# A change to a kernel

A Trainium2 kernel in raw Bass. Each change is traced through the code before it is run; then its result is given, and at the end why.

## The inputs

From the reference program:

~~~python
D_MODEL = 1024
BATCH = 1
SEQ = 512
DEPTH = 1
DEC_BATCH = 8
DEC_SEQ = 1
PAST_LEN = 2048
PAGE_SIZE = 128
HEAD_DIM = 64
HEADS_A = 8
DILATED_CONFIGS = ((128, 1), (512, 4), (2048, 16))
WINDOW_A = 2048
HEADS_B = 8
KV_HEADS_B = 2
GROUP_B = HEADS_B // KV_HEADS_B
WINDOW_B = 128
BLOCK = 128
ROPE_THETA = 10000.0
NORM_EPS = 1e-6
NEG_INF = -1e30
SCALE = HEAD_DIM ** -0.5
WIDTH_A = HEADS_A * HEAD_DIM
WIDTH_B = HEADS_B * HEAD_DIM
KV_WIDTH_B = KV_HEADS_B * HEAD_DIM
IN_WIDTHS = (WIDTH_A, WIDTH_A, WIDTH_A, WIDTH_B, KV_WIDTH_B, KV_WIDTH_B, D_MODEL, D_MODEL)
D_IN = sum(IN_WIDTHS)
SPLIT_POINTS = tuple(int(v) for v in np.cumsum(IN_WIDTHS)[:-1])
N_KEYS = 128
N_EXPERTS = N_KEYS * N_KEYS
PEER_HEADS = 8
PEER_TOPK = 16
PEER_HALF = 128
PEER_QUERY_DIM = 2 * PEER_HALF
PEER_CHUNK = 128
kernel_name = 'hybrid_dilated_swa_peer_step'
_drawn_inputs = setup_inputs
def setup_inputs(seed: int = 0) -> dict:
    key = jax.random.key(seed)
    ks = jax.random.split(key, 20)
    def nrm(k, shape, scale):
        return jax.random.normal(k, shape, jnp.float32) * scale
    win_a = min(WINDOW_A, PAST_LEN)
    win_b = min(WINDOW_B, PAST_LEN)
    return {
        'x_prompt': nrm(ks[0], (BATCH, SEQ, D_MODEL), 1.0),
        'x_sample': nrm(ks[1], (DEC_BATCH, DEC_SEQ, D_MODEL), 1.0),
        'cache_a_k': nrm(ks[2], (DEPTH, DEC_BATCH, win_a, HEADS_A, HEAD_DIM), 1.0),
        'cache_a_v': nrm(ks[3], (DEPTH, DEC_BATCH, win_a, HEADS_A, HEAD_DIM), 1.0),
        'cache_b_k': nrm(ks[4], (DEPTH, DEC_BATCH, win_b, KV_HEADS_B, HEAD_DIM), 1.0),
        'cache_b_v': nrm(ks[5], (DEPTH, DEC_BATCH, win_b, KV_HEADS_B, HEAD_DIM), 1.0),
        'norm_mix': 1.0 + nrm(ks[6], (DEPTH, D_MODEL), 0.1),
        'w_in': nrm(ks[7], (DEPTH, D_MODEL, D_IN), D_MODEL ** -0.5),
        'w_branch_a': nrm(ks[8], (DEPTH, WIDTH_A, D_MODEL), WIDTH_A ** -0.5),
        'w_branch_b': nrm(ks[9], (DEPTH, WIDTH_B, D_MODEL), WIDTH_B ** -0.5),
        'w_out': nrm(ks[10], (DEPTH, D_MODEL, D_MODEL), D_MODEL ** -0.5),
        'sink_b': nrm(ks[11], (DEPTH, HEADS_B), 0.5),
        'norm_ffn': 1.0 + nrm(ks[12], (DEPTH, D_MODEL), 0.1),
        'w_peer_q': nrm(ks[13], (DEPTH, D_MODEL, PEER_HEADS * PEER_QUERY_DIM), D_MODEL ** -0.5),
        'peer_sub_keys': nrm(ks[14], (DEPTH, 2, N_KEYS, PEER_HALF), PEER_HALF ** -0.5),
        'peer_u': nrm(ks[15], (DEPTH, N_EXPERTS, D_MODEL), D_MODEL ** -0.5),
        'peer_v': nrm(ks[16], (DEPTH, N_EXPERTS, D_MODEL), 0.5),
        'norm_final': 1.0 + nrm(ks[17], (D_MODEL,), 0.1),
    }
def setup_inputs(seed=0):
    import zlib
    import numpy as np
    out = dict(_drawn_inputs(seed))
    spreads = {}
    factors = {'sink_b': 7.301}
    for name, (base, spread) in spreads.items():
        noise = np.random.default_rng([zlib.crc32(name.encode()), seed]).standard_normal(out[name].shape)
        drawn = base * np.exp(spread * noise) if base else spread * noise
        out[name] = __import__('jax').numpy.asarray(drawn.astype(out[name].dtype))
    for name, factor in factors.items():
        out[name] = (out[name] * factor).astype(out[name].dtype)
    return out
~~~

## The kernel

This version passes the check below. Parts that the changes do not touch are left out, as marked.

~~~python
import numpy as np
import concourse.bass as bass
from concourse import mybir
from contextlib import ExitStack
P = 128
D = 1024
KO = D // P
SEQ, DEC, PAST = 512, 8, 2048
TILES = SEQ // P
SAMPLE = TILES
ALL = TILES + 1
HD, HA, HB, KVB = 64, 8, 8, 2
NH = HA + HB
WA, WB, WK = HA * HD, HB * HD, KVB * HD
QA, KA, VA, QB, KB, VB = 0, WA, 2 * WA, 3 * WA, 3 * WA + WB, 3 * WA + WB + WK
ZW = 3 * WA + WB + 2 * WK
D_IN = ZW + 2 * D
SCALE = HD ** -0.5
NEG = -1e30
EPS = 1e-6
CHUNK = 512
NK, PH, TOPK = 128, 8, 16
SLOTS = PH * TOPK
RECTS = [(0, 1, 16), (1, 1, 8), (2, 2, 5), (4, 4, 3), (8, 8, 1)]
assert all(any(a0 <= a < a0 + na and b < nb for a0, na, nb in RECTS)
           for a in range(TOPK) for b in range(TOPK) if (a + 1) * (b + 1) <= TOPK)
RECTS_AT = [(a, na, nb, sum(m * n for _, m, n in RECTS[:i])) for i, (a, na, nb) in enumerate(RECTS)]
CAND = sum(m * n for _, m, n in RECTS)
LOW = -3e38
FAR = 96
QUAD = 4
GATES = 4 * ALL
SLOT0, LAG = 41, 12
UQ = (TILES * SLOTS + DEC) // QUAD
PROMPT_Q = TILES * SLOTS // QUAD
TILE_Q = SLOTS // QUAD
def head_at(t, h):
    return 34 + 3 * h if t == 0 else SLOT0 + 22 + 25 * (t - 1) + 3 * h
def layout():
    plan = [[] for _ in range(SLOT0 + UQ + LAG + 6)]
    def put(x, *piece):
        plan[x].append(piece)
    for q in range(UQ + LAG):
        put(SLOT0 + q, "quad", q)
    for i in range(TILES * NH):
        x = i if i < SLOT0 else SLOT0 + (i - SLOT0) // 2
        t, hd = divmod(i, NH)
        if hd == 0 and t == 0:
            put(x, "gate", 0)
            put(x, "gate", 1)
            put(x, "turned", 0)
            put(x, "gate", 2)
            put(x, "first", 0)
            put(x, "gate", 3)
        elif hd == 0:
            put(x, "turned", t)
            put(x, "post", t - 1)
            put(x, "first", t)
        put(x, "att", t, hd)
        if hd == NH - 1:
            put(x, "end", t)
        if i + 4 < GATES:
            put(x, "gate", i + 4)
        if i < DEC:
            put(x, "sample_qk", i)
        elif i == 8:
            put(x, "sample_soft")
        elif i == 9:
            put(x, "sample_norm")
        elif i == 10:
            put(x, "sample_turn")
        elif 11 <= i < 15:
            put(x, "sample_pv", 2 * (i - 11))
            put(x, "sample_pv", 2 * (i - 11) + 1)
        elif i == 15:
            put(x, "sample_own")
    put(SLOT0 + 12, "post", TILES - 1)
    for t, (a, b, c, d, e) in {0: (23, 25, 27, 29, 30), 1: (41, 42, 43, 43, 44), 2: (45, 46, 47, 47, 48),
                               SAMPLE: (49, 50, 51, 51, 52), 3: (54, 55, 56, 56, 57)}.items():
        put(a, "branches", t, 0)
        put(b, "branches", t, 1)
        put(c, "merged", t)
        put(d, "out", t, 0)
        put(e, "out", t, 1)
    for t in range(ALL):
        x = head_at(t, 0)
        put(x - 3, "square", t)
        put(x - 2, "norm", t)
        put(x - 1, "hidden", t)
        for h in range(PH):
            x = head_at(t, h)
            for lag, stage in ((0, "query"), (0, "query_out"), (1, "score"), (1, "score_out"), (2, "lists"), (3, "sums"), (4, "pick"),
                               (5, "weigh")):
                put(x + lag, stage, t, h)
    put(head_at(SAMPLE, PH - 1) + 6, "sample_turn_lists")
    for t in range(TILES):
        for i in range(3):
            put(SLOT0 + (t + 1) * TILE_Q + LAG + i, "finish", t, i)
    for i in range(3):
        put(SLOT0 + UQ + LAG + i, "finish", SAMPLE, i)
    return plan
PLAN = layout()
USES = {"gate": 1, "turned": 4, "post": 2, "sample_soft": 2, "sample_turn": 1, "branches": 2, "merged": 2, "out": 1,
        "hidden": 2, "query": 1, "score": 1, "sample_turn_lists": 2}
MISC = {}
for _pieces in PLAN:
    for _piece in _pieces:
        for _j in range(USES.get(_piece[0], 0)):
            MISC[_piece + (_j,)] = len(MISC)
MISC0 = 5
MIX_ORDER = {t: i for i, t in enumerate((0, 1, 2, SAMPLE, 3))}
EARLY = 72
def ring(slots, buffers):
    where, filled, before, last = [], [], [], {}
    for s in range(slots):
        b = buffers(s)
        where.append(b)
        before.append(last.get(b))
        filled.append(where.count(b))
        last[b] = s
    return where, filled, before
UR, VR = 4, 8
U_AT, U_FILL, U_OLD = ring(TILES * SLOTS + DEC, lambda s: (0, 1, 3)[s % 3] if s < EARLY else s % UR)
V_AT, V_FILL, V_OLD = ring(TILES * SLOTS + DEC, lambda s: s % VR)
def hybrid_step_kernel(nc, x_p, x_s, cak, cav, cbk, cbv, g_mix, w_in, w_a, w_b, w_o, sink, g_ffn, w_pq, subk,
                       pu, pv, g_fin, masks_d, rope_d, sbias_d, ident_d, iota_d,
                       y_p, y_s, akp, avp, bkp, bvp, aks, avs, bks, bvs):
    f32, u32 = mybir.dt.float32, mybir.dt.uint32
    ALU, ACT, AX = mybir.AluOpType, mybir.ActivationFunctionType, mybir.AxisListType
    q_scratch = nc.dram_tensor("q_scratch", (DEC, WA + WB), f32).ap()
    g_scratch = nc.dram_tensor("g_scratch", (DEC, 2 * D), f32).ap()
    hn_scratch = nc.dram_tensor("hn_scratch", (DEC, D), f32).ap()
    with ExitStack() as ctx:
        def sb(name, shape, dt=f32):
            return ctx.enter_context(nc.sbuf_tensor(name, shape, dt))
        KTW, KBTW = (WA // P) * SEQ, KVB * SEQ
        arena = sb("arena", [P, ALL * ZW + KTW + KBTW])
        GT = sb("GT", [P, ALL, 2 * D])
        WR = sb("WR", [P, 16 * D])
        XS = sb("XS", [P, KO * ALL * P])
        PP = sb("PP", [P, 2 * D])
        GF = sb("GF", [P, 2 * D])
        ident = sb("ident", [P, P])
        skT = sb("skT", [P, 2, NK])
        iota = sb("iota", [P, CAND])
        gmix = sb("gmix", [P, KO])
        nsink = sb("nsink", [P, HB])
        nsink_bh = sb("nsink_bh", [DEC * HB, 1])
        stats = sb("stats", [P, 96])
        e_all = sb("e_all", [P, 2, SLOTS], u32)
        gate_all = sb("gate_all", [P, 2, SLOTS])
        dots = sb("dots", [P, 16, QUAD])
        gelus = sb("gelus", [P, 16, QUAD])
        wq = sb("wq", [P, 16, QUAD])
        oTs = sb("oTs", [P, KO, DEC])
        idxT = sb("idxT", [P, DEC], u32)
        gateT = sb("gateT", [P, DEC])
        sdots = sb("sdots", [P, 2, DEC])
        WM = sb("WM", [P, DEC, DEC])
        eq = sb("eq", [P, TOPK, CAND])
        topif = sb("topif", [P, 2, 2, TOPK])
        cs = sb("cs", [P, 2, CAND])
        ce = sb("ce", [P, 2, CAND])
        best = sb("best", [P, 2, TOPK])
        bpos = sb("bpos", [P, 2, TOPK], u32)
        bposf = sb("bposf", [P, TOPK])
        gexp = sb("gexp", [P, 2, TOPK])
        Z = arena[:, 0:ALL * ZW].rearrange("p (t n) -> p t n", t=ALL)
        KT = arena[:, ALL * ZW:ALL * ZW + KTW].rearrange("p (c n) -> p c n", c=WA // P)
        KBT = arena[:, ALL * ZW + KTW:ALL * ZW + KTW + KBTW].rearrange("p (g n) -> p g n", g=KVB)
        xT = XS[:, :].rearrange("p (k n) -> p k n", k=KO)
        w_ring = [WR[:, i * KO * CHUNK:(i + 1) * KO * CHUNK].rearrange("p (k n) -> p k n", k=KO) for i in range(2)]
        qT = arena[:, SAMPLE * ZW:SAMPLE * ZW + D].rearrange("p (k n) -> p k n", k=KO)
        O = arena[:, SAMPLE * ZW + D:SAMPLE * ZW + 2 * D]
        KD = arena[:, SAMPLE * ZW + 2 * D:SAMPLE * ZW + 2 * D + 4 * HD]
        oT = [Z[:, t, 0:D].rearrange("p (k n) -> p k n", k=KO) for t in range(TILES)]
        Pr = PP[:, 0:D].rearrange("p (a n) -> p a n", a=2)
        PrT = PP[:, D:2 * D].rearrange("p (a n) -> p a n", a=2)
        maskA = GF[:, 0:4 * P]
        maskB = GF[:, 4 * P:6 * P]
        rope = GF[:, 768:768 + ALL * 2 * HD].rearrange("p (t c d) -> p t c d", t=ALL, c=2)
        sbias = GF[0:DEC * HB, 1408:2048]
        KVW = 3 * WA + 2 * WK
        SA = WR[:, 8 * D:16 * D]
        kv = [SA[:, i * KVW:(i + 1) * KVW] for i in range(2)]
        s0 = 2 * KVW
        prod = SA[:, s0:s0 + 3 * WA]
        qbc = [SA[:, s0 + 3 * WA + i * D:s0 + 3 * WA + (i + 1) * D] for i in range(2)]
        s1 = s0 + 3 * WA + 2 * D
        sS = SA[:, s1:s1 + 5 * 64].rearrange("p (c n) -> p c n", c=5)
        sP = SA[0:64, s1 + 320:s1 + 320 + 640]
        sPT = SA[:, s0:s0 + 320].rearrange("p (c n) -> p c n", c=5)
        vals = kv + [SA[:, s0 + 320:s0 + 320 + KVW]]
        w_ab = WR[:, 0:8 * D].rearrange("p (k n) -> p k n", k=8)
        w_out = WR[:, 8 * D:16 * D].rearrange("p (k n) -> p k n", k=KO)
        mT = XS[:, 4 * D:5 * D].rearrange("p (k n) -> p k n", k=KO)
        gate_a = [GT[:, t, 0:D] for t in range(TILES)] + [Z[:, 1, 0:D]]
        gate_b = [GT[:, t, D:2 * D] for t in range(TILES)] + [Z[:, 2, 0:D]]
        hidden, resid = gate_a, gate_b
        w_q0 = GT[:, SAMPLE, :].rearrange("p (k n) -> p k n", k=KO)
        w_q = WR[:, :].rearrange("p (k n) -> p k n", k=KO)
        gfin, gffn = Z[:, 3, D:2 * D], GF[:, D:2 * D]
        hnT = XS[:, 0:D].rearrange("p (k n) -> p k n", k=KO)
        qpT = XS[:, D:D + 512].rearrange("p (b c n) -> p b c n", b=2, c=2)
        Ssc = XS[:, D + 512:2 * D].rearrange("p (b c n) -> p b c n", b=2, c=2)
        eF = GF[:, 768:768 + SLOTS]
        topv = GF[:, 896:960].rearrange("p (b c k) -> p b c k", b=2, c=2)
        topi = GF[:, 960:1024].bitcast(u32).rearrange("p (b c k) -> p b c k", b=2, c=2)
        U = [XS[:, (2 + j) * D:(3 + j) * D] for j in range(3)] + [Z[:, 0, 0:D]]
        V = [arena[:, ALL * ZW + j * D:ALL * ZW + (j + 1) * D] for j in range(3)] + [PP[:, 0:D], PP[:, D:2 * D]]
        V += [Z[:, t, D:2 * D] for t in range(3)]
        diag = [Z[:, j // 2, 2 * D + (j % 2) * P:2 * D + (j % 2 + 1) * P] for j in range(8)]
        hbc = [WR[:, j * D:(j + 1) * D] for j in range(DEC)]
        junk = O
        ss, std, rstd = stats[:, 0:5], stats[:, 5:10], stats[:, 10:15]
        nm, den, rden, es = stats[:, 16:32], stats[:, 32:48], stats[:, 48:64], stats[:, 64:72]
        hss, hstd, hrstd = stats[:, 72:73], stats[:, 73:74], stats[:, 74:75]
        yss, ysum, ystd, yrstd = stats[:, 76:78], stats[:, 78:79], stats[:, 79:80], stats[:, 80:81]
        gsum, grec = stats[:, 82:84], stats[:, 84:86]
        nm_s, den_s, rden_s, es_s = stats[:, 86:88], stats[:, 88:90], stats[:, 92:94], stats[0:64, 94:95]
        epsc = stats[:, 90:91]
        bank = [ctx.enter_context(nc.psum_tensor(f"bank{i}", [P, CHUNK], f32)) for i in range(8)]
        acc = [bank[6:8], bank[2:4]]
        S = {}
        def sem(name):
            S[name] = ctx.enter_context(nc.semaphore(name))
            return S[name]
        full = [sem(f"full{i}") for i in range(8)]
        free = [sem(f"free{i}") for i in range(8)]
        for n in ("x_in", "const_in", "w_in0", "w_in1", "wab_in", "wout_in", "wq_in", "wq0_in", "gffn_in", "gfin_in",
                  "x_zero", "copies", "stat", "std", "rstd", "xs", "rot", "rot_s", "probs", "pv", "onorm", "merged",
                  "x_again", "dve", "kvzero", "q_out", "kv_in0", "kv_in1", "q_in0", "q_in1", "v_in0", "v_in1", "v_in2",
                  "qk", "sP", "sE", "sW", "sO", "sT", "hn", "hstat", "hstd", "u_used", "v_used", "gelu", "w", "diag",
                  "ystat", "ysum", "ystd", "y_out", "gexp_in", "gexp", "chosen", "listed", "gated", "y_ready", "hn_out",
                  "id_in", "es_in", "es_out", "sg", "swm", "tT", "kd", "eps", "g_out", "ga_in", "gb_in"):
            sem(n)
        stored = [sem(f"stored{t}") for t in range(TILES)]
        u_landed = [sem(f"u_landed{j}") for j in range(UR)]
        v_landed = [sem(f"v_landed{j}") for j in range(VR)]
        hb_in = [sem(f"hb_in{b}") for b in range(DEC)]
        block = ctx.enter_context(nc.Block())
        w_in_v = w_in.rearrange("(k p) n -> p k n", p=P)
        w_a_v = w_a.rearrange("(k p) n -> p k n", p=P)
        w_b_v = w_b.rearrange("(k p) n -> p k n", p=P)
        w_o_v = w_o.rearrange("(k p) n -> p k n", p=P)
        w_pq_v = w_pq.rearrange("(k p) n -> p k n", p=P)
        CHUNK_AT = [QA, KA, VA, QB] + [ZW + c * CHUNK for c in range(4)]
        XLOADS, CONSTS = 16 * ALL, 16 * 14
        Z_ORDER = (SAMPLE, 0, 1, 2, 3)
        def misc_bank(*item):
            return 4 + MISC[item] % 2
        def filled(eng, *item):
            eng.wait_ge(full[misc_bank(*item)], MISC0 + MISC[item] // 2 + 1)
            return bank[misc_bank(*item)]
        def emptied(eng, *item):
            eng.wait_ge(free[misc_bank(*item)], MISC0 + MISC[item] // 2 + 1)
        def nth(t, hd):
            return 5 + 8 * t + hd // 2
        @block.sync
        def _(sp):
            for t in range(TILES):
                sp.dma_start(GT[:, t, 0:D], x_p[t * P:(t + 1) * P, :]).then_inc(S["x_in"], 16)
            sp.wait_ge(S["x_zero"], 1)
            sp.dma_start(GT[0:DEC, SAMPLE, 0:D], x_s).then_inc(S["x_in"], 16)
            sp.dma_start(ident[:, :], ident_d).then_inc(S["id_in"], 16)
            sp.dma_start(gmix[:, :], g_mix.rearrange("(k p) -> p k", p=P), allow_slow_non_contiguous=True).then_inc(S["id_in"], 16)
            sp.dma_start(w_ring[1][:, :, 0:2 * WK], w_in_v[:, :, KB:KB + 2 * WK]).then_inc(S["w_in1"], 16)
            sp.dma_start(w_ring[0], w_in_v[:, :, 0:CHUNK]).then_inc(S["w_in0"], 16)
            sp.dma_start(GF[:, 0:768], masks_d).then_inc(S["const_in"], 16)
            sp.dma_start(GF[:, 768:1408], rope_d).then_inc(S["const_in"], 16)
            sp.dma_start(sbias, sbias_d).then_inc(S["const_in"], 16)
            sp.dma_start(iota[:, :], iota_d.partition_broadcast(P)).then_inc(S["const_in"], 16)
            sp.dma_start(nsink[:, :], sink.partition_broadcast(P)).then_inc(S["const_in"], 16)
            for b in range(DEC):
                sp.dma_start(nsink_bh[b * HB:(b + 1) * HB, :], sink.rearrange("(h o) -> h o", o=1)).then_inc(S["const_in"], 16)
            sp.dma_start(skT[:, :, :], subk.rearrange("c n d -> n c d")).then_inc(S["const_in"], 16)
            copies = [(c[b], o[b]) for b in range(DEC) for c, o in ((cak, aks), (cav, avs))]
            def copy_a(times=1):
                for _ in range(times):
                    src, dst = copies.pop(0)
                    n = (PAST - 1) * WA // 64
                    sp.dma_start(dst[0:PAST - 1, :].rearrange("s n -> (s n)").rearrange("(a n) -> a n", n=n),
                                 src[1:PAST, :].rearrange("s n -> (s n)").rearrange("(a n) -> a n", n=n)).then_inc(S["copies"], 16)
            def chunk(c):
                sp.dma_start(w_ring[c % 2], w_in_v[:, :, CHUNK_AT[c]:CHUNK_AT[c] + CHUNK]).then_inc(S[f"w_in{c % 2}"], 16)
            def past(k, landed, ca, cb, b):
                sp.dma_start(k[:, 0:WA], ca[b, PAST - P:PAST, :]).then_inc(landed, 16)
                sp.dma_start(k[0:FAR, WA:2 * WA], ca[b, PAST - CHUNK:PAST - P:4, :]).then_inc(landed, 16)
                sp.dma_start(k[0:FAR, 2 * WA:3 * WA], ca[b, 0:PAST - CHUNK:16, :]).then_inc(landed, 16)
                sp.dma_start(k[:, 3 * WA:3 * WA + WK], cb[b, :, :]).then_inc(landed, 16)
            def present(k, landed, na, nb, b):
                sp.dma_start(k[FAR:FAR + 1, WA:2 * WA], na[b, PAST - 1:PAST, :]).then_inc(landed, 16)
                sp.dma_start(k[0:1, 3 * WA + WK:KVW], nb[b, P - 1:P, :]).then_inc(landed, 16)
            sp.dma_start(bks[:, 0:P - 1, :], cbk[:, 1:P, :]).then_inc(S["copies"], 16)
            sp.dma_start(bvs[:, 0:P - 1, :], cbv[:, 1:P, :]).then_inc(S["copies"], 16)
            sp.wait_ge(full[2 + SAMPLE], 1)
            chunk(1)
            copy_a(2)
            sp.wait_ge(S["kvzero"], 2)
            for b in range(2):
                past(kv[b], S[f"kv_in{b}"], cak, cbk, b)
            sp.wait_ge(full[5], 2)
            chunk(2)
            copy_a(2)
            sp.wait_ge(full[5], 3)
            chunk(3)
            copy_a(2)
            sp.wait_ge(full[5], 4)
            chunk(4)
            copy_a(2)
            sp.wait_ge(S["rot_s"], 1)
            sp.dma_start(q_scratch[:, 0:WA], Z[0:DEC, SAMPLE, QA:QA + WA]).then_inc(S["q_out"], 16)
            sp.dma_start(q_scratch[:, WA:WA + WB], Z[0:DEC, SAMPLE, QB:QB + WB]).then_inc(S["q_out"], 16)
            sp.dma_start(aks[:, PAST - 1, :], Z[0:DEC, SAMPLE, KA:KA + WA]).then_inc(S["q_out"], 16)
            sp.dma_start(avs[:, PAST - 1, :], Z[0:DEC, SAMPLE, VA:VA + WA]).then_inc(S["q_out"], 16)
            sp.dma_start(bks[:, P - 1, :], Z[0:DEC, SAMPLE, KB:KB + WK]).then_inc(S["q_out"], 16)
            sp.dma_start(bvs[:, P - 1, :], Z[0:DEC, SAMPLE, VB:VB + WK]).then_inc(S["q_out"], 16)
            sp.wait_ge(S["q_out"], 96)
            for b in range(2):
                present(kv[b], S[f"kv_in{b}"], aks, bks, b)
                sp.dma_start(qbc[b], q_scratch[b, :].partition_broadcast(P)).then_inc(S[f"q_in{b}"], 16)
            sp.wait_ge(full[5], 5)
            chunk(5)
            for t in range(TILES):
                sp.wait_ge(S["rot"], t + 1)
                rows = slice(t * P, (t + 1) * P)
                sp.dma_start(akp[rows, :], Z[:, t, KA:KA + WA]).then_inc(stored[t], 16)
                sp.dma_start(avp[rows, :], Z[:, t, VA:VA + WA]).then_inc(stored[t], 16)
                if t == TILES - 1:
                    sp.dma_start(bkp, Z[:, t, KB:KB + WK]).then_inc(stored[t], 16)
                    sp.dma_start(bvp, Z[:, t, VB:VB + WK]).then_inc(stored[t], 16)
            for b in range(2, DEC):
                if b in (3, 7):
                    filled(sp, "gate", 4 if b == 3 else 9, 0)
                    chunk(6 if b == 3 else 7)
                sp.wait_ge(S["qk"], b - 1)
                past(kv[b % 2], S[f"kv_in{b % 2}"], cak, cbk, b)
                present(kv[b % 2], S[f"kv_in{b % 2}"], aks, bks, b)
                sp.dma_start(qbc[b % 2], q_scratch[b, :].partition_broadcast(P)).then_inc(S[f"q_in{b % 2}"], 16)
                if b in (2, 4, 6):
                    copy_a()
            sp.wait_ge(S["qk"], DEC)
            for b in range(DEC):
                if b >= 3:
                    sp.wait_ge(S["sO"], b - 2)
                past(vals[b % 3], S[f"v_in{b % 3}"], cav, cbv, b)
                present(vals[b % 3], S[f"v_in{b % 3}"], avs, bvs, b)
                if b == 2:
                    sp.wait_ge(S["sW"], 2)
                    sp.dma_start(gffn, g_ffn.partition_broadcast(P)).then_inc(S["gffn_in"], 16)
            emptied(sp, "gate", GATES - ALL, 0)
            sp.dma_start(g_scratch, GT[0:DEC, SAMPLE, :]).then_inc(S["g_out"], 16)
            filled(sp, "gate", GATES - 1, 0)
            sp.dma_start(w_ab[:, 0:4, :], w_a_v).then_inc(S["wab_in"], 16)
            sp.dma_start(w_ab[:, 4:8, :], w_b_v).then_inc(S["wab_in"], 16)
            sp.wait_ge(S["sO"], DEC)
            sp.dma_start(w_out, w_o_v).then_inc(S["wout_in"], 16)
            sp.wait_ge(S["g_out"], 16)
            def query_weights(h):
                if h:
                    filled(sp, "query", 0, h - 1, 0)
                sp.dma_start(w_q0, w_pq_v[:, :, 2 * h * P:(2 * h + 2) * P]).then_inc(S["wq0_in"], 16)
            def x_again(t):
                sp.wait_ge(S["merged"], 2 * MIX_ORDER[t] + 2)
                n = P if t < TILES else DEC
                sp.dma_start(gate_b[t][0:n, :], x_p[t * P:(t + 1) * P, :] if t < TILES else x_s).then_inc(S["x_again"], 16)
            query_weights(0)
            copy_a(2)
            x_again(0)
            copy_a(len(copies))
            query_weights(1)
            query_weights(2)
            query_weights(3)
            x_again(1)
            sp.dma_start(gate_a[SAMPLE][0:DEC, :], g_scratch[:, 0:D]).then_inc(S["ga_in"], 16)
            query_weights(4)
            x_again(2)
            sp.dma_start(gate_b[SAMPLE][0:DEC, :], g_scratch[:, D:2 * D]).then_inc(S["gb_in"], 16)
            query_weights(5)
            query_weights(6)
            x_again(SAMPLE)
            query_weights(7)
            sp.wait_ge(S["onorm"], 2 * TILES)
            sp.wait_ge(stored[3], 64)
            sp.dma_start(gfin, g_fin.partition_broadcast(P)).then_inc(S["gfin_in"], 16)
            x_again(3)
            filled(sp, "out", 3, 1, 0)
            for c in range(4):
                sp.dma_start(w_q[:, :, c * CHUNK:(c + 1) * CHUNK], w_pq_v[:, :, c * CHUNK:(c + 1) * CHUNK]).then_inc(S["wq_in"], 16)
            def answer(t):
                sp.wait_ge(S["y_ready"], t + 1)
                sp.dma_start(y_p[t * P:(t + 1) * P, :], resid[t]).then_inc(S["y_out"], 16)
            answer(0)
            answer(1)
            sp.wait_ge(S["hn"], ALL)
            sp.dma_start(hn_scratch, hidden[SAMPLE][0:DEC, :]).then_inc(S["hn_out"], 16)
            answer(2)
            sp.wait_ge(S["hn_out"], 16)
            filled(sp, "query", SAMPLE, PH - 1, 0)
            for b in range(DEC):
                sp.dma_start(hbc[b], hn_scratch[b, :].partition_broadcast(P)).then_inc(hb_in[b], 16)
            answer(3)
            sp.wait_ge(S["y_ready"], ALL)
            sp.dma_start(y_s, resid[SAMPLE][0:DEC, :]).then_inc(S["y_out"], 16)
            sp.wait_ge(S["y_out"], 16 * ALL)
            for t in range(TILES):
                sp.wait_ge(stored[t], 32 if t < TILES - 1 else 64)
            sp.wait_ge(S["copies"], 16 * 18)
        @block.gpsimd
        def _(pool):
            nc.gpsimd.memset(GT[:, SAMPLE, 0:D], 0.0).then_inc(S["x_zero"], 1)
            nc.gpsimd.memset(epsc, EPS).then_inc(S["eps"], 1)
            nc.gpsimd.memset(WM[:, :, :], 0.0).then_inc(S["eps"], 1)
            nc.gpsimd.memset(kv[0], 0.0).then_inc(S["kvzero"], 1)
            nc.gpsimd.memset(kv[1], 0.0).then_inc(S["kvzero"], 1)
            def gather(dst, table, idx, landed):
                nc.gpsimd.indirect_dma_start(dst, None, table, bass.IndirectOffsetOnAxis(ap=idx, axis=0))\
                    .then_inc(landed, 16)
            def expert(s):
                if s >= TILES * SLOTS:
                    return idxT[:, s - TILES * SLOTS:s - TILES * SLOTS + 1]
                return e_all[:, s // SLOTS % 2, s % SLOTS:s % SLOTS + 1]
            def fetch_u(s):
                if s == TILES * SLOTS:
                    pool.wait_ge(S["tT"], 1)
                elif s < TILES * SLOTS and s % TOPK == 0:
                    pool.wait_ge(S["chosen"], s // TOPK + 1)
                if s == EARLY:
                    filled(pool, "out", 3, 1, 0)
                if U_OLD[s] is not None:
                    pool.wait_ge(S["u_used"], U_OLD[s] + 1)
                pool.nop(nofuse=True)
                gather(U[U_AT[s]], pu, expert(s), u_landed[U_AT[s]])
            def fetch_v(s):
                if s == 0:
                    pool.wait_ge(S["onorm"], 2 * TILES)
                    for t in range(3):
                        pool.wait_ge(stored[t], 32)
                if V_OLD[s] is not None:
                    pool.wait_ge(S["v_used"], V_OLD[s] + 1)
                pool.nop(nofuse=True)
                gather(V[V_AT[s]], pv, expert(s), v_landed[V_AT[s]])
            for pieces in PLAN:
                for piece in pieces:
                    if piece[0] == "quad":
                        q = piece[1]
                        for j in range(QUAD):
                            if q < UQ:
                                fetch_u(q * QUAD + j)
                            if q >= LAG:
                                fetch_v((q - LAG) * QUAD + j)
        @block.scalar
        def _(act):
            act.wait_ge(S["x_in"], XLOADS)
            act.wait_ge(S["eps"], 1)
            for t in range(ALL):
                nc.scalar.activation(GT[:, t, D:2 * D], GT[:, t, 0:D], ACT.Square, accum_out=ss[:, t:t + 1])\
                    .then_inc(S["stat"], 1)
            act.wait_ge(S["stat"], ALL)
            nc.scalar.activation(std, ss, ACT.Sqrt, bias=epsc, scale=1.0 / D).then_inc(S["std"], 1)
            for m in range(ALL):
                act.wait_ge(full[2 + m], 1)
                nc.scalar.activation(Z[:, m, KB:KB + 2 * WK], bank[2 + m][:, 0:2 * WK], ACT.Copy).then_inc(free[2 + m], 1)
            for c in range(4):
                for m in Z_ORDER:
                    act.wait_ge(full[2 + m], 2 + c)
                    nc.scalar.activation(Z[:, m, CHUNK_AT[c]:CHUNK_AT[c] + CHUNK], bank[2 + m][:, :], ACT.Copy)\
                        .then_inc(free[2 + m], 1)
            def evac(dst, *item, blocks=4, cols=P):
                b = filled(act, *item)
                nc.scalar.activation(dst, b[:, 0:blocks * P].rearrange("p (k n) -> p k n", n=P)[:, :, 0:cols], ACT.Copy)\
                    .then_inc(free[misc_bank(*item)], 1)
            def exp_scores(t, hd):
                n = (t + 1) * P if hd < HA else min(t + 1, 2) * P
                act.wait_ge(free[hd % 2], nth(t, hd) + 1)
                nc.scalar.activation(Pr[:, hd % 2, 0:n], Pr[:, hd % 2, 0:n], ACT.Exp, bias=nm[:, hd:hd + 1], scale=-1.0,
                                     accum_out=den[:, hd:hd + 1]).then_inc(S["probs"], 1)
            def turn_out(t, hd):
                n = (t + 1) * P if hd < HA else min(t + 1, 2) * P
                act.wait_ge(full[2 + hd % 2], nth(t, hd) + 1)
                if hd >= 2 or t:
                    act.wait_ge(S["pv"], NH * t + hd - 1)
                nc.scalar.activation(PrT[:, hd % 2, 0:n], bank[2 + hd % 2][:, 0:n], ACT.Copy).then_inc(free[2 + hd % 2], 1)
            def quad(q):
                if 1 <= q <= PROMPT_Q:
                    i = q - 1
                    if i >= 16:
                        act.wait_ge(S["w"], i - 15)
                    act.wait_ge(S["u_used"], QUAD * q)
                    nc.scalar.activation(gelus[:, i % 16, :], dots[:, i % 16, :], ACT.Gelu).then_inc(S["gelu"], 1)
                elif q == UQ:
                    act.wait_ge(S["u_used"], TILES * SLOTS + DEC)
                    nc.scalar.activation(sdots[:, 1, :], sdots[:, 0, :], ACT.Gelu).then_inc(S["sg"], 1)
                v = q - LAG
                if 0 <= v < PROMPT_Q:
                    if v == 0:
                        act.wait_ge(S["onorm"], 2 * TILES)
                        act.wait_ge(stored[TILES - 1], 64)
                    act.wait_ge(S["w"], v + 1)
                    for j in range(QUAD):
                        s = QUAD * v + j
                        if s >= 8:
                            act.wait_ge(S["v_used"], s - 7)
                        nc.scalar.activation(diag[s % 8], ident[:, :], ACT.Copy, scale=wq[:, v % 16, j:j + 1])\
                            .then_inc(S["diag"], 1)
            for pieces in PLAN:
                for stage, *at in pieces:
                    if stage == "quad":
                        quad(at[0])
                    elif stage == "gate":
                        c, m = at[0] // ALL, Z_ORDER[at[0] % ALL]
                        b = filled(act, "gate", at[0], 0)
                        nc.scalar.activation(GT[:, m, c * CHUNK:(c + 1) * CHUNK], b[:, :], ACT.Sigmoid)\
                            .then_inc(free[misc_bank("gate", at[0], 0)], 1)
                    elif stage == "turned":
                        t = at[0]
                        if t == 0:
                            act.wait_ge(S["q_out"], 96)
                        evac(qT[:, 0:4, :], "turned", t, 0)
                        evac(KT[:, :, t * P:(t + 1) * P], "turned", t, 1)
                        evac(qT[:, 4:8, :], "turned", t, 2)
                        evac(KBT[:, :, t * P:(t + 1) * P], "turned", t, 3, blocks=2)
                    elif stage == "first":
                        exp_scores(at[0], 0)
                        exp_scores(at[0], 1)
                    elif stage == "att":
                        t, hd = at
                        turn_out(t, hd)
                        if hd + 2 < NH:
                            exp_scores(t, hd + 2)
                    elif stage == "end":
                        act.wait_ge(S["es_in"], at[0] + 2)
                        nc.scalar.activation(es, es, ACT.Exp).then_inc(S["es_out"], 1)
                    elif stage == "post":
                        t = at[0]
                        act.wait_ge(stored[t], 32 if t < TILES - 1 else 64)
                        evac(oT[t][:, 0:4, :], "post", t, 0)
                        evac(oT[t][:, 4:8, :], "post", t, 1)
                    elif stage == "sample_soft":
                        act.wait_ge(S["sP"], 2)
                        nc.scalar.activation(sP[:, 0:384], sP[:, 0:384], ACT.Exp, bias=nm_s[0:64, 0:1], scale=-1.0,
                                             accum_out=den_s[0:64, 0:1]).then_inc(S["sE"], 1)
                        nc.scalar.activation(sP[:, 384:640], sP[:, 384:640], ACT.Exp, bias=nm_s[0:64, 1:2], scale=-1.0,
                                             accum_out=den_s[0:64, 1:2]).then_inc(S["sE"], 1)
                        act.wait_ge(S["es_in"], 1)
                        nc.scalar.activation(es_s, es_s, ACT.Exp).then_inc(S["es_out"], 1)
                    elif stage == "sample_turn":
                        b = filled(act, "sample_turn", 0)
                        nc.scalar.activation(sPT, b[:, 0:320].rearrange("p (c n) -> p c n", c=5), ACT.Copy)\
                            .then_inc(free[misc_bank("sample_turn", 0)], 1)
                    elif stage == "merged":
                        n = P if at[0] < TILES else DEC
                        evac(mT[:, 0:4, 0:n], "merged", at[0], 0, cols=n)
                        evac(mT[:, 4:8, 0:n], "merged", at[0], 1, cols=n)
                    elif stage == "square":
                        t = at[0]
                        emptied(act, "out", t, 0, 0)
                        emptied(act, "out", t, 1, 0)
                        nc.scalar.activation(XS[:, 0:D], resid[t], ACT.Square, accum_out=hss).then_inc(S["hstat"], 1)
                        act.wait_ge(S["hstat"], t + 1)
                        nc.scalar.activation(hstd, hss, ACT.Sqrt, bias=epsc, scale=1.0 / D).then_inc(S["hstd"], 1)
                    elif stage == "hidden":
                        evac(hnT[:, 0:4, :], "hidden", at[0], 0)
                        evac(hnT[:, 4:8, :], "hidden", at[0], 1)
                    elif stage == "query_out":
                        t, h = at
                        evac(qpT[:, h % 2, :, :], "query", t, h, 0, blocks=2)
                    elif stage == "score_out":
                        t, h = at
                        n = PH * t + h
                        if n >= 2:
                            act.wait_ge(S["listed"], n - 1)
                        evac(Ssc[:, h % 2, :, :], "score", t, h, 0, blocks=2)
                    elif stage == "pick":
                        n, h = PH * at[0] + at[1], at[1]
                        act.wait_ge(S["gexp_in"], n + 1)
                        nc.scalar.activation(gexp[:, h % 2, :], gexp[:, h % 2, :], ACT.Exp, accum_out=gsum[:, h % 2:h % 2 + 1])\
                            .then_inc(S["gexp"], 1)
                    elif stage == "finish" and at[1] == 0:
                        t = at[0]
                        n, b = (P if t < TILES else DEC), acc[t % 2]
                        act.wait_ge(S["v_used"], SLOTS * (t + 1) if t < TILES else TILES * SLOTS + DEC)
# ... lines 583 to 591 left out
        def _(pe):
            pe.wait_ge(S["id_in"], 32)
            def transpose_x(m):
                pe.wait_ge(S["xs"], m + 1)
                for half in range(2):
                    if m:
                        pe.wait_ge(free[half], m)
                    for k in range(4):
                        col = D + (4 * half + k) * P
                        last = nc.tensor.transpose(bank[half][:, k * P:(k + 1) * P], GT[:, m, col:col + P], ident[:, :])
                    last.then_inc(full[half], 1)
# ... lines 603 to 621 left out
            def take(*item):
                i = MISC[item]
                pe.wait_ge(free[4 + i % 2], MISC0 + i // 2)
                return bank[4 + i % 2], full[4 + i % 2]
            def transposes(src, blocks, *item):
                b, landed = take(*item)
                for k in range(blocks):
                    last = nc.tensor.transpose(b[:, k * P:(k + 1) * P], src[:, k * P:(k + 1) * P], ident[:, :])
                last.then_inc(landed, 1)
            def span(t, hd):
                return (0, t + 1) if hd < HA else (max(t - 1, 0), t + 1)
            def score(t, hd):
                lo, hi = span(t, hd)
                h = hd % 8
                r = slice(HD * (h % 2), HD * (h % 2) + HD)
                pe.wait_ge(free[hd % 2], nth(t, hd))
                keys = KT[r, h // 2, lo * P:hi * P] if hd < HA else KBT[r, h // 4, lo * P:hi * P]
                nc.tensor.matmul(bank[hd % 2][:, 0:(hi - lo) * P], qT[r, (hd // 8) * 4 + h // 2, :], keys,
                                 start=True, stop=True).then_inc(full[hd % 2], 1)
            def turn(t, hd):
                lo, hi = span(t, hd)
                pe.wait_ge(S["probs"], t * NH + hd + 1)
                pe.wait_ge(free[2 + hd % 2], nth(t, hd))
                for k in range(hi - lo):
                    last = nc.tensor.transpose(bank[2 + hd % 2][:, k * P:(k + 1) * P], Pr[:, hd % 2, k * P:(k + 1) * P], ident[:, :])
                last.then_inc(full[2 + hd % 2], 1)
# ... lines 648 to 675 left out
            def quad(q):
                v = q - LAG
                if not 0 <= v < UQ:
                    return
# ... lines 680 to 707 left out
            for pieces in PLAN:
                for stage, *at in pieces:
# ... lines 710 to 741 left out
                    elif stage == "end":
                        values(at[0], NH - 1)
                    elif stage == "post":
                        t = at[0]
                        pe.wait_ge(S["onorm"], 2 * t + 2)
                        transposes(O[:, 0:CHUNK], 4, "post", t, 0)
                        transposes(O[:, CHUNK:D], 4, "post", t, 1)
                    elif stage == "sample_soft":
                        pe.wait_ge(S["qk"], DEC)
# ... lines 751 to 768 left out
                    elif stage == "branches":
# ... lines 770 to 774 left out
                        else:
                            emptied(pe, "post", t, 0)
                            emptied(pe, "post", t, 1)
                        outs = oT[t] if t < TILES else oTs
                        for br in range(2):
# ... lines 780 to 838 left out
        def _(dve):
            V_ = nc.vector
            marks = [0]
            def mark(ins):
                ins.then_inc(S["dve"], 1)
                marks[0] += 1
            def settle():
                dve.wait_ge(S["dve"], marks[0])
# ... lines 847 to 862 left out
            def rotate(t):
                dve.wait_ge(free[2 + t], 5)
                for src, heads in ((QA, 2 * HA), (QB, HB + KVB)):
# ... lines 866 to 868 left out
                    H = HD // 2
# ... lines 870 to 880 left out
            def scored(t, hd):
                lo, hi = (0, t + 1) if hd < HA else (max(t - 1, 0), t + 1)
                n = (hi - lo) * P
                mask = maskA[:, 4 * P - n:4 * P] if hd < HA else maskB[:, 2 * P - n:2 * P]
                dve.wait_ge(full[hd % 2], nth(t, hd) + 1)
                if hd >= 2 or t:
                    dve.wait_ge(full[2 + hd % 2], nth(t, hd))
                V_.tensor_tensor_reduce(out=Pr[:, hd % 2, 0:n], in0=bank[hd % 2][:, 0:n], in1=mask, scale=-SCALE,
                                        scalar=3e38 if hd < HA else nsink[:, hd - HA:hd - HA + 1],
                                        op0=ALU.add, op1=ALU.min, accum_out=nm[:, hd:hd + 1]).then_inc(free[hd % 2], 1)
            def normalise(t, br):
# ... lines 892 to 901 left out
                else:
                    dve.wait_ge(S["probs"], NH * t + 8)
                    if t:
                        filled(dve, "post", t - 1, 0)
                        filled(dve, "post", t - 1, 1)
                mark(V_.reciprocal(rden[:, hs], den[:, hs]))
                settle()
# ... lines 909 to 949 left out
            def sample_norm():
                dve.wait_ge(S["sE"], 2)
                dve.wait_ge(S["es_out"], 1)
                mark(V_.tensor_tensor(den_s[0:64, 1:2], den_s[0:64, 1:2], es_s, ALU.add))
                settle()
                mark(V_.reciprocal(rden_s[0:64, :], den_s[0:64, :]))
                settle()
                V_.tensor_scalar(sP[:, 0:384], sP[:, 0:384], rden_s[0:64, 0:1], None, ALU.mult).then_inc(S["sW"], 1)
                V_.tensor_scalar(sP[:, 384:640], sP[:, 384:640], rden_s[0:64, 1:2], None, ALU.mult).then_inc(S["sW"], 1)
            def sample_own():
                dve.wait_ge(S["sO"], DEC)
                for r in range(2):
                    rows = slice(HD * r, HD * r + HD)
                    src = bank[6][rows, 0:4 * 66].rearrange("p (c x) -> p c x", x=66)[:, :, r:r + 57:8]
                    mark(V_.tensor_copy(oTs[rows, 0:4, :], src))
                    for g in range(KVB):
                        src = bank[6][g * HD:(g + 1) * HD, 256:320].rearrange("p (b h) -> p h b", h=HB)[:, 4 * g + r:4 * g + r + 3:2, :]
                        mark(V_.tensor_copy(oTs[rows, 4 + 2 * g:6 + 2 * g, :], src))
                settle()
                dve.sem_inc(S["sT"], 1)
                dve.sem_inc(free[6], 1)
# ... lines 971 to 992 left out
            def lists(t, h):
                emptied(dve, "score", t, h, 0)
                settle()
                best16([(Ssc[:, h % 2, c, :], topv[:, h % 2, c, :], topi[:, h % 2, c, :]) for c in range(2)])
                V_.tensor_copy(topif[:, h % 2, :, :], topi[:, h % 2, :, :]).then_inc(S["listed"], 1)
# ... lines 998 to 1033 left out
            def weigh(t, h):
                n = PH * t + h
                dve.wait_ge(S["gexp"], n + 1)
                mark(V_.reciprocal(grec[:, h % 2:h % 2 + 1], gsum[:, h % 2:h % 2 + 1]))
                settle()
                V_.tensor_scalar(gate_all[:, t % 2, h * TOPK:(h + 1) * TOPK], gexp[:, h % 2, :], grec[:, h % 2:h % 2 + 1], None,
                                 ALU.mult).then_inc(S["gated"], 1)
# ... lines 1041 to 1158 left out
_INS = ['x_prompt', 'x_sample', 'cache_a_k', 'cache_a_v', 'cache_b_k', 'cache_b_v', 'norm_mix', 'w_in', 'w_branch_a',
        'w_branch_b', 'w_out', 'sink_b', 'norm_ffn', 'w_peer_q', 'peer_sub_keys', 'peer_u', 'peer_v', 'norm_final']
_OUTS = [(1, SEQ, D), (DEC, 1, D), (1, 1, SEQ, HA, HD), (1, 1, SEQ, HA, HD), (1, 1, P, KVB, HD), (1, 1, P, KVB, HD),
         (1, DEC, PAST, HA, HD), (1, DEC, PAST, HA, HD), (1, DEC, P, KVB, HD), (1, DEC, P, KVB, HD)]
def _tables():
    t, s = np.arange(P)[:, None], np.arange(P)[None, :]
    def count_a(off, near):
        n = (near & (off <= 128)).astype(int) + (off % 4 == 0) + (off % 16 == 0)
        return np.where(off >= 0, n, 0)
    def bias(n):
        return np.where(n > 0, np.log(np.maximum(n, 1)) / SCALE, NEG)
# ... lines 1170 to 1188 left out
    sb = np.tile(sb.astype(np.float32), (DEC * HB, 1))
    return {"masks": masks, "rope": rope.reshape(P, -1), "sbias": sb, "ident": np.eye(P, dtype=np.float32),
            "iota": np.arange(CAND, dtype=np.float32)}
def kernel(**inputs):
# ... lines 1193 to 1196 left out
    arrays, args = {}, []
    named = [(n, np.ascontiguousarray(inputs[n])) for n in _INS] + list(_tables().items())
    for name, a in named:
        arrays[f"in_{name}_dram"] = a
        args.append(nc.dram_tensor(f"in_{name}_dram", a.shape, _mybir.dt.from_np(a.dtype), kind="ExternalInput").ap())
    for i, shape in enumerate(_OUTS):
        args.append(nc.dram_tensor(f"out_{i}_dram", shape, _mybir.dt.float32, kind="ExternalOutput").ap())
# ... lines 1204 to 1213 left out
~~~

## The check

Each version is built for the chip and then run in the instruction-level simulator with its race detector on. The run must end, and the outputs must be finite and agree with the reference within bounds. A version can fail by a data race, a semaphore race, a deadlock, NaN or inf, wrong values, a read of memory that it has not written, or a refusal by the build. The simulator fills memory that was never written with NaN and refuses most reads of bytes that still belong to an earlier tile. The race detector takes semaphore waits and drains, with what follows from them, as order. Queue order serves between TensorE's matmuls and transposes, except in the row-tile case below; on another engine it does not order a compute instruction's write after an earlier compute instruction's read, whatever the distance. It also counts as data races, when nothing orders them, two engines on one PSUM bank and 32-partition quadrant, reads included; two matmuls from different row tiles of one tiling mode into one bank and quadrant; and two Pool instructions in which different Q7 cores both read or both write the same 16 partitions, the cores being counted from each operand's start partition. A wait on an engine's compute instruction covers its earlier compute instructions. Most reads of SBUF or PSUM bytes last written under another tensor's name are refused, padding included.

## Change 1, to the kernel above

~~~diff
--- before.py
+++ after.py
@@ -30,7 +30,7 @@
 FAR = 96
 QUAD = 4
 GATES = 4 * ALL
-SLOT0, LAG = 41, 12
+SLOT0, LAG = 64, 4
 UQ = (TILES * SLOTS + DEC) // QUAD
 PROMPT_Q = TILES * SLOTS // QUAD
 TILE_Q = SLOTS // QUAD
@@ -74,9 +74,9 @@
             put(x, "sample_pv", 2 * (i - 11) + 1)
         elif i == 15:
             put(x, "sample_own")
-    put(SLOT0 + 12, "post", TILES - 1)
-    for t, (a, b, c, d, e) in {0: (23, 25, 27, 29, 30), 1: (41, 42, 43, 43, 44), 2: (45, 46, 47, 47, 48),
-                               SAMPLE: (49, 50, 51, 51, 52), 3: (54, 55, 56, 56, 57)}.items():
+    put(SLOT0, "post", TILES - 1)
+    for t, (a, b, c, d, e) in {0: (23, 25, 27, 29, 30), 1: (41, 42, 43, 43, 44), 2: (50, 51, 52, 52, 53),
+                               SAMPLE: (54, 55, 56, 56, 57), 3: (65, 66, 67, 67, 68)}.items():
         put(a, "branches", t, 0)
         put(b, "branches", t, 1)
         put(c, "merged", t)
@@ -109,7 +109,7 @@
             MISC[_piece + (_j,)] = len(MISC)
 MISC0 = 5
 MIX_ORDER = {t: i for i, t in enumerate((0, 1, 2, SAMPLE, 3))}
-EARLY = 72
+EARLY = 24
 def ring(slots, buffers):
     where, filled, before, last = [], [], [], {}
     for s in range(slots):
@@ -374,12 +374,12 @@
             x_again(1)
             sp.dma_start(gate_a[SAMPLE][0:DEC, :], g_scratch[:, 0:D]).then_inc(S["ga_in"], 16)
             query_weights(4)
+            query_weights(5)
+            query_weights(6)
             x_again(2)
             sp.dma_start(gate_b[SAMPLE][0:DEC, :], g_scratch[:, D:2 * D]).then_inc(S["gb_in"], 16)
-            query_weights(5)
-            query_weights(6)
+            query_weights(7)
             x_again(SAMPLE)
-            query_weights(7)
             sp.wait_ge(S["onorm"], 2 * TILES)
             sp.wait_ge(stored[3], 64)
             sp.dma_start(gfin, g_fin.partition_broadcast(P)).then_inc(S["gfin_in"], 16)
~~~

### Trace

1. The hunks, in order.
 - `SLOT0, LAG = 64, 4`: the start of the quads and the delay from U gathers to V gathers; touches `PLAN`, `MISC`, banks 2, 3, 6, 7, the V ring and `diag`.
 - `post` of tile 3 at 64; mix steps of tiles 2, SAMPLE and 3 moved: misc banks 4 and 5, `mT`, `merged`, `x_again`.
 - `EARLY = 24`: U ring layout and the pool wait at slot 24.
 - SP queue: `query_weights(5)`, `(6)` ahead of `x_again(2)`, `(7)` ahead of `x_again(SAMPLE)`.

2. Plan. TILES*NH = 64, so every `att` i sits at x = i. UQ = 520/4 = 130, so the plan has 64+130+4+6 = 204 entries. The last `finish` is at 64+134+2 = 200 and `sample_turn_lists` at 161+21+6 = 188. Every index fits.

3. Does each mix step follow its inputs? `post` t is at 16(t+1): 16, 32, 48, 64. Branches are at 23, 41, 50, 54, 65. Tile 3 merges at 67, `out` at 67 and 68. `square` steps are at 31, 83, 108, 133, 158, each after its `out`. The order 0, 1, 2, SAMPLE, 3 still matches `MIX_ORDER`. `MISC` is rebuilt from `PLAN`, and the engines walk that list, so bank parity and counts follow.

4. Can SP block PE? Tile 0 queries are at 34+3h. `query_weights(4)` follows `x_again(1)`, `merged` 4 at about 43; query 4 is at 46. Weights 5 and 6 wait for queries 4 and 5 at 46 and 49, needed at 49 and 52. Then `x_again(2)` needs `merged` 6, by 52, and feeds `out` 2 after the merge at 52. Weights 7 wait for query 6 at 52 and are needed at 55. `x_again(SAMPLE)` needs `merged` 8 by 56 and serves `out` at 56. Each wait looks backward in the plan, so no cycle forms here.

5. Does `gate_b[SAMPLE]` still avoid `oT[2]`, the same bytes `Z[:, 2, 0:D]`? Its DMA stays behind `x_again(2)`, which waits `2 * MIX_ORDER[t] + 2` = 6: both halves of tile 2 are merged. `gate_a[SAMPLE]` has the same guard through tile 1. Branches SAMPLE start at 54, after both issues.

6. U ring. Slots 0 to 23 use buffers 0, 1, 3; slot 24 uses 0 with predecessor 21; slot 26 is the first on buffer 2, which is `mT` (XS 4D:5D). `if s == EARLY: filled(pool, "out", 3, 1, 0)` precedes it on the same queue, after PE has read `mT`. A smaller EARLY loses nothing there.

7. Can that wait deadlock? Slot 24 is fetched in quad 6, x = 70. PE reaches `out` 3,1 at 68 behind quad 4, v = 0, needing V slots 0 to 3 and `diag`. Pool issues those in quad 4, before the wait. ACT needs `w` 1, which follows the GELU of ACT quad 1. The DVE line for `w` is in left-out `quad`; a delay of up to four quads is met.

8. V buffers over KT, KBT, PP and Z: `fetch_v(0)` waits `onorm` 8 and `stored[t]` 32, so attention reads and stores are over. `diag` additionally waits `stored[TILES - 1]`. Slot 8 waits `v_used` 1; Pool's U run is held only by V quad q−6.

9. Accumulators: tile 0 uses banks 6 and 7 from x = 68, after `onorm` 8. Tile 1 uses banks 2 and 3 from 100; tile 2 returns to 6 and 7 at 132, its predecessor's `finish` at 100. SAMPLE starts at 196, while tile 2 finishes at 164. Order in time is plan order; the exact PE waits are left out.

10. `e_all` parity: tile 0's last V quad is 35, x = 99, and tile 2 picks at about 115. Tile 1 ends at 131 against 140. The shorter LAG releases these entries with margin.

11. `junk = O` is read by `post` 3 at 64, and quad 0 precedes that piece. Whether any slot writes `junk` is not shown: DVE's `quad` is left out. The kernel before the change ran quads from 41, during attention, so if quads write `junk`, an early alternative must exist. If it keys on EARLY, slot 24 lands only after `out` 3,1, past the transposes of `post` 3.

12. Tail: ACT does the sample GELU at quad 130, PE takes v = 128 at quad 132; two quads remain for the DVE weights, whose line is left out. SP waits `y_ready` 3 (about 166) and query SAMPLE 7 (182) before loading `hbc`, used at 192.

13. No printed line yields a fault. The riskiest new access is the gather into `mT`'s bytes at slot 26, closed by the `out` 3,1 wait at EARLY; the hidden DVE delay of `w` and the use of `junk` remain as doubts. The forecast is a pass.

Verdict before the run: it passes the check (chance of passing: 80 in 100).

### Result

The version passed the check. It also gave the right result on a Trainium2 chip.

## Why change 1 passed

A near version deadlocked:

~~~text
DeadlockException: Deadlock detected!
simulate(): machine quiescent with 6 timeline(s) still parked — deadlock:
  Core 0: DVE waits for PE, PE waits for SP, SP waits for DVE.
  Core 0: DVE is stuck at I-13541 (EventSemaphore, just before kernel.py:888): full0 (Sem100) is 31 and must be >= 32. PE I-9423 (Matmult, kernel.py:639) would add 1, but comes 27 instructions after I-9393, where PE is stuck; 5 more instructions would add to it.
  Core 0: PE is stuck at I-9393 (EventSemaphore, just before kernel.py:823): wq0_in (Sem123) is 80 and must be >= 96. SP I-275 (DMACopy, kernel.py:362) would add 16, but comes 2 instructions after I-272, where SP is stuck; 2 more instructions would add to it.
[cut]
~~~

From that version to this one:

~~~diff
--- before.py
+++ after.py
@@ -375,10 +375,10 @@
             sp.dma_start(gate_a[SAMPLE][0:DEC, :], g_scratch[:, 0:D]).then_inc(S["ga_in"], 16)
             query_weights(4)
+            query_weights(5)
+            query_weights(6)
             x_again(2)
             sp.dma_start(gate_b[SAMPLE][0:DEC, :], g_scratch[:, D:2 * D]).then_inc(S["gb_in"], 16)
-            query_weights(5)
-            query_weights(6)
+            query_weights(7)
             x_again(SAMPLE)
-            query_weights(7)
             sp.wait_ge(S["onorm"], 2 * TILES)
             sp.wait_ge(stored[3], 64)
~~~

The tight place is SP's queue, where loads of the tile 0 query weights share an order with waits on the merges. Tile 0's queries stand at 34 + 3h: query 5 at 49, query 6 at 52, query 7 at 55. This change moves the merge of tile 2 from 47 to 52 and that of SAMPLE from 51 to 56. `x_again` waits `2 * MIX_ORDER[t] + 2`, so 6 and 8.

The near version had `x_again(2)` ahead of `query_weights(5)`. Its PE is stuck with `wq0_in` at 80, needing 96: five loads landed and the sixth, `query_weights(5)`, was missing. SP I-275 stands behind the stuck I-272, likely the wait for `merged` 6. DVE needs `full0` at 32, which by `nth(3, 4) + 1` is 32, the scores of tile 3 head 4; PE I-9423 would give it, 27 instructions after the stuck one. DVE therefore could not reach the branches of tile 2 at 50 and 51, which raise `merged` to 6.

Here loads 5 and 6 precede `x_again(2)` and load 7 precedes `x_again(SAMPLE)`. Each load waits on the preceding query, at 46, 49 and 52.

Before change 1 the old order was safe because merges at 47 and 51 preceded queries 5 and 7. The rule, that a queue's waits block its later DMAs, comes from the code and the message.

The trace in hindsight. Step 4 decided it: it set the waits of `query_weights` 4 to 7 and of `x_again` for tiles 1, 2 and SAMPLE against the plan and found no cycle; such a cycle is the near version's fault.

Step 8 is false in "Pool's U run is held only by V quad q−6". `fetch_u` also waits on `chosen`, on `u_used` and, at slot 24, on the `out` 3,1 bank. The conclusion drawn there stands.

Steps 7, 9, 11 and 12 rested in part on left-out lines: the DVE source of `w`, the PE accumulator waits, the use of `junk`, and the sample weights. Step 11's "an early alternative must exist" was a guess. The pass settles these doubts for the simulated run, without showing which hidden lines do it; the chip run gave the right result.

To carry over. When merge steps move later in a plan, place each wait of the shared DMA queue on the new plan and check that no load needed before that step is queued behind the wait for it.
